# A change to a kernel

A Trainium2 kernel in Tile for eight cores. Each change is traced through the code before it is run; then its result is given, and at the end why.

## The inputs

From the reference program:

~~~python
D_MODEL = 2048
BATCH = 1
SEQ = 256
DEPTH = 1
GRID_W = 64
CTX_LEN = 256
EPS = 1e-6
N_MOD = 6
DN_HEADS = 8
DN_DK = 128
DN_DV = 128
DN_CONV = 5
DN_CHUNK = 64
MLA_HEADS = 8
MLA_Q_RANK = 512
MLA_KV_RANK = 256
MLA_NOPE = 128
MLA_ROPE = 64
MLA_V = 128
MLA_SCALE = (MLA_NOPE + MLA_ROPE) ** -0.5
Q_BLOCK = 128
ROPE_BASE = 10000.0
FN_GROUPS = 4
FN_GROUP_W = 256
N_BRANCH = 3
BRANCH_W = DN_HEADS * DN_DV
FF_HIDDEN = ((8 * D_MODEL + 3 * 256 - 1) // (3 * 256)) * 256
DN_QKV_W = DN_HEADS * (2 * DN_DK + DN_DV)
DN_Z_W = DN_HEADS * DN_DV
FN_W = FN_GROUPS * FN_GROUP_W
IN_SPLITS = (DN_QKV_W, DN_Z_W, 2 * DN_HEADS, 2 * DN_HEADS, MLA_Q_RANK, MLA_KV_RANK, MLA_ROPE, FN_W, N_BRANCH * D_MODEL)
N_IN = sum(IN_SPLITS)
kernel_name = "hybrid_dit_deltanet_fnet_mla"
_drawn_inputs = setup_float32
def setup_float32(seed: int = 0) -> dict:
    key = jax.random.key(0)
    ks = jax.random.split(key, 20)
    f32 = jnp.float32
    nrm = lambda k, shape, scale: jax.random.normal(k, shape, f32) * scale
    dt = jnp.exp(jax.random.uniform(ks[10], (DEPTH, 2, DN_HEADS), f32, minval=math.log(1e-3), maxval=math.log(1e-1)))
    return {
        "x": nrm(ks[0], (BATCH, SEQ, D_MODEL), 1.0),
        "c": nrm(ks[1], (BATCH, D_MODEL), 1.0),
        "ctx": nrm(ks[2], (BATCH, CTX_LEN, D_MODEL), 1.0),
        "c_ctx": nrm(ks[3], (D_MODEL,), 1.0),
        "w_ada": nrm(ks[4], (DEPTH, D_MODEL, N_MOD * D_MODEL), 0.5 * D_MODEL ** -0.5),
        "b_ada": nrm(ks[5], (DEPTH, N_MOD * D_MODEL), 0.02),
        "norm_g": 1.0 + nrm(ks[6], (DEPTH, 4, D_MODEL), 0.05),
        "w_in": nrm(ks[7], (DEPTH, D_MODEL, N_IN), D_MODEL ** -0.5),
        "dn_conv": nrm(ks[8], (DEPTH, DN_CONV, DN_QKV_W), DN_CONV ** -0.5),
        "dn_a_log": jnp.log(jax.random.uniform(ks[9], (DEPTH, 2, DN_HEADS), f32, minval=1.0, maxval=16.0)),
        "dn_dt_bias": dt + jnp.log(-jnp.expm1(-dt)),
        "dn_norm_g": 1.0 + nrm(ks[11], (DEPTH, DN_DV), 0.05),
        "mla_q_norm_g": 1.0 + nrm(ks[12], (DEPTH, MLA_Q_RANK), 0.05),
        "mla_kv_norm_g": 1.0 + nrm(ks[13], (DEPTH, MLA_KV_RANK), 0.05),
        "w_uq": nrm(ks[14], (DEPTH, MLA_Q_RANK, MLA_HEADS * (MLA_NOPE + MLA_ROPE)), MLA_Q_RANK ** -0.5),
        "w_ukv": nrm(ks[15], (DEPTH, MLA_KV_RANK, MLA_HEADS * (MLA_NOPE + MLA_V)), MLA_KV_RANK ** -0.5),
        "w_branch": nrm(ks[16], (DEPTH, N_BRANCH, BRANCH_W, D_MODEL), BRANCH_W ** -0.5),
        "w_out": nrm(ks[17], (DEPTH, D_MODEL, D_MODEL), D_MODEL ** -0.5),
        "w_ffn_in": nrm(ks[18], (DEPTH, D_MODEL, 2 * FF_HIDDEN), D_MODEL ** -0.5),
        "w_ffn_out": nrm(ks[19], (DEPTH, FF_HIDDEN, D_MODEL), FF_HIDDEN ** -0.5),
    }
def setup_float32(seed=0):
    import zlib
    import numpy as np
    out = dict(_drawn_inputs(seed))
    spreads = {}
    factors = {'dn_norm_g': 5.722, 'mla_q_norm_g': 8.0, 'mla_kv_norm_g': 8.0}
    for name, (base, spread) in spreads.items():
        noise = np.random.default_rng([zlib.crc32(name.encode()), seed]).standard_normal(out[name].shape)
        drawn = base * np.exp(spread * noise) if base else spread * noise
        out[name] = __import__('jax').numpy.asarray(drawn.astype(out[name].dtype))
    for name, factor in factors.items():
        out[name] = (out[name] * factor).astype(out[name].dtype)
    return out
def setup_inputs():
    return {k: jnp.asarray(v).astype(jnp.bfloat16) for k, v in setup_float32(0).items()}
~~~

## The kernel

This version passes the check below. Parts that the changes do not touch are left out, as marked.

~~~python
import math
import ml_dtypes
import numpy as np
import concourse.bass as bass
from concourse import mybir
BF = mybir.dt.bfloat16
F32 = mybir.dt.float32
AF = mybir.ActivationFunctionType
ALU = mybir.AluOpType
GRP = [list(range(8))]
EPS = 1e-6
NEG = -30000.0
MS = 108
def input_shard_spec():
    return {}
def _consts():
    i = np.arange(128)
    J, I = i[:, None], i[None, :]
    ident = np.eye(128)
    ones = np.ones((128, 128))
    tri = [(J <= I) * 1.0, (J >= I) * 1.0]
    mstrict = [np.where(J < I, 0.0, NEG), np.where(J > I, 0.0, NEG)]
# ... lines 23 to 26 left out
        same = (J // (2 * s)) == (I // (2 * s))
# ... lines 28 to 37 left out
        blk, off = k // 16, k % 16
        if blk in (0, 2):
# ... lines 40 to 57 left out
    C, S = np.cos(w) / 16.0, np.sin(w) / 16.0
# ... lines 59 to 87 left out
def kernel(tc, ins, outs):
# ... lines 89 to 93 left out
    NC = allc.shape[1]
    NEARLY = 256
    pid = nc.sync.partition_id()
    pida = nc.scalar.partition_id()
    V, A, T = nc.vector, nc.scalar, nc.tensor
    with tc.sbuf_pool(name="wp", bufs=1) as wp, tc.sbuf_pool(name="sb", bufs=1) as sb, \
            tc.psum_pool(name="ps", bufs=3) as pp, \
            tc.manual_schedule(engines={mybir.EngineType.SP}):
        def psD(shape, dt=F32, name="pd"):
            return pp.tile(shape, dt, name=name, tag="d", bufs=3)
        def psM(shape, dt=F32, name="pm"):
            return pp.tile(shape, dt, name=name, tag="m", bufs=2)
        def psF(shape, dt=F32, name="pf"):
            return pp.tile(shape, dt, name=name, tag="f", bufs=2)
        def st(shape, dt=BF, name="t", tag=None, bufs=1):
            return sb.tile(shape, dt, name=name, tag=tag or name, bufs=bufs)
        OVB, OVC, OVD, OVE = 52608, 68992, 93568, 109952
        def ov(shape, name, off, dt=BF):
            return wp.tile(shape, dt, name=name, offset=off)
        def acts(name):
            return tc.keep_in_program_order(A.preload_act_table_set(name)).ins
        LNEXP, SILU = "natural_log_exp_and_others", "silu_and_others"
        A.preload_act_table_set(LNEXP)
        wuq = ov([MS, 6, 256], "wuq", 142720)
        wkv = st([MS, 3, 256], name="wkv")
        gqk = st([MS, 9], name="gqk")
# ... lines 120 to 128 left out
        const = st([128, NC], name="const")
        def cst(n, a=0, b=None):
            o, w = off[n]
            return const[:, o + a:o + (w if b is None else b)]
        xc = st([128, 4, 256], name="xc")
        A.dma_start(out=cstg[0:16, :], in_=ins["c"][0].rearrange("(k f) -> k f", f=128))
        A.dma_start(out=cstg[16:32, :], in_=ins["c_ctx"].rearrange("(k f) -> k f", f=128))
        A.dma_start(out=const[:, 0:NEARLY], in_=c_dram[:, 0:NEARLY])
# ... lines 137 to 145 left out
        A.dma_start(out=stage[123:124, :], in_=ins["dn_norm_g"][:, :])
        ada01 = [ov([128, 16, 256], f"ada{s}", OVB + 8192 * s) for s in range(2)]
        def ada_src(s, k0, k1):
            return ins["w_ada"][0][k0 * 128:k1 * 128, bass.ds(pid * 256 + s * 2048, 256)].rearrange("(k p) c -> p k c", p=128)
        for s in range(2):
            for k0 in (0, 8):
                nc.sync.dma_start(out=ada01[s][:, k0:k0 + 8, :], in_=ada_src(s, k0, k0 + 8))
        win = ins["w_in"][0]
        def gate(dst, src):
            V.tensor_copy(dst, src)
        def wload(name, c0, n, o, ksplit=1, after=None):
            w = ov([128, 16, n], name, o)
            if after is not None:
                gate(w[0:1, 0:1, 0:2], after)
            kk = 16 // ksplit
            for q in range(ksplit):
                nc.sync.dma_start(out=w[:, q * kk:(q + 1) * kk, :],
                                  in_=win[q * kk * 128:(q + 1) * kk * 128, bass.ds(c0, n)].rearrange("(k p) c -> p k c", p=128))
            return w
        w_misc = wload("w_misc", 4096 + pid * MS, MS, 0)
        w_k = wload("w_k", pid * 128 + 1024, 128, 7552)
# ... lines 167 to 170 left out
        lqs = st([128, 1], F32, name="lqs")
# ... lines 172 to 174 left out
        one = st([128, 1], F32, name="one")
        V.memset(one[:], 1.0)
        ident, ones = cst("ident"), cst("ones")
        def rsqrt(out, in_, n, tmp, bias=None):
            A.activation(tmp, in_, AF.Ln, bias=epst[0:tmp.shape[0], :], scale=1.0 / n)
            A.activation(out, tmp, AF.Exp, bias=zero[0:tmp.shape[0], :] if bias is None else bias[0:tmp.shape[0], :], scale=-0.5)
        def sigm(out, in_, tmp):
            A.activation(tmp, in_, AF.Exp, scale=-1.0)
            A.activation(tmp, tmp, AF.Ln, bias=one[0:tmp.shape[0], :])
            A.activation(out, tmp, AF.Exp, scale=-1.0)
        def allgather(dst, src, pat="R p f -> S p R f"):
            with tc.collective(replica_groups=GRP, shared_outs=[dst], sems=1) as cc:
                n = cc.remote_dma_broadcast_einops(dst, src, remote_sem=cc.sems[0], repeat=pat)
                cc.wait_inc(cc.sems[0], n, acquire=[dst])
        cnt = [0]
        def evac(out, in_):
            cnt[0] += 1
            if cnt[0] % 2:
                A.copy(out, in_)
            else:
                V.tensor_copy(out, in_)
        ss = st([128, 4], F32, name="ss")
        for i in range(4):
            junk = st([128, 256], name="junk", tag="junk", bufs=2)
            V.scalar_tensor_tensor(junk[:], in0=xc[:, i, :], scalar=1.0, in1=xc[:, i, :], op0=ALU.mult, op1=ALU.mult, accum_out=ss[:, i:i + 1])
        ssa = st([128, 8, 4], F32, name="ssa")
        hTt = [ov([128, 8, 512], f"hT{t}", OVD + 8192 * t) for t in range(2)]
        misc = ov([MS, 8, 512], "misc", OVE)
        cps = psM([128, 32], BF, name="cps")
        T.transpose(cps[:], cstg[:], ident[0:32, 0:32])
# ... lines 205 to 211 left out
        vec = st([128, 128], F32, name="vec")
        def vecs(a, b):
            vps = psM([128, 128], BF, name="vps")
            T.transpose(vps[:], stage[:], ident)
            V.tensor_copy(vec[:, a:b], vps[:, a:b])
        vecs(32, 128)
        scv = sc[:].rearrange("p (a k) -> p k a", a=2)
        mps = psM([128, 2, 2, 2], name="mps")
        for s in range(2):
            for t in range(2):
                for k in range(16):
                    T.matmul(mps[:, s, t, :], lhsT=ada01[s][:, k, t * 128:(t + 1) * 128], rhs=scv[:, k, :], start=k == 0, stop=k == 15)
        bv = vec[:, 96:108].rearrange("p (t s) -> p s t", t=2)
        gv = vec[:, 32:40].rearrange("p (t n) -> p n t", t=2)
        smod = st([128, 2, 2], F32, name="smod")
        amod = st([128, 2, 2], F32, name="amod")
        ex = lambda ap: ap.unsqueeze(2).to_broadcast([128, 2, 2])
        V.tensor_tensor(smod[:], mps[:, 0], ex(bv[:, 0]), op=ALU.add)
        V.tensor_tensor(amod[:], mps[:, 1], ex(bv[:, 1]), op=ALU.add)
        V.scalar_tensor_tensor(amod[:], in0=amod[:], scalar=1.0, in1=ex(gv[:, 0]), op0=ALU.add, op1=ALU.mult)
        hsrc = ov([128, 2, 512], "hsrc", OVC + 20480)
        xsn = ov([128, 4, 256], "xsn", OVC + 22528)
        KO = [2 * r + t for t in range(2) for r in range(8)]
        def hT(k, a, b):
            return hTt[k % 2][:, k // 2, a:b]
        def proj(ps, w, a=0, b=512):
            for n, k in enumerate(KO):
                T.matmul(ps, lhsT=w[:, k, :], rhs=hT(k, a, b), start=n == 0, stop=n == 15)
        misc_s = st([MS, 512], name="misc_s")
        with tc.collective(replica_groups=GRP, shared_outs=[ssa[:], hTt[0][:], hTt[1][:], misc[:]], sems=4) as cc:
            ccx = [cc]
            def bcast(i, dst, src, cc=None):
                cc = cc or ccx[0]
                n = cc.remote_dma_broadcast_einops(dst, src, remote_sem=cc.sems[i], repeat="R p f -> S p R f")
                cc.wait_inc(cc.sems[i], n, acquire=[dst])
            bcast(0, ssa[:], ss[:])
            sst = st([128, 4], F32, name="sst")
            V.tensor_reduce(sst[:], ssa[:].rearrange("p r f -> p f r"), axis=mybir.AxisListType.X, op=ALU.add)
            r0 = st([128, 4], F32, name="r0")
            r0t = st([128, 4], F32, name="r0t")
            rsqrt(r0[:], sst[:], 2048, r0t[:])
            for i in range(4):
                V.tensor_scalar(xsn[:, i, :], xc[:, i, :], r0[:, i:i + 1], None, op0=ALU.mult)
            for t in range(2):
                tp = psD([128, 4, 128], BF, name="tp")
                for i in range(4):
                    T.transpose(tp[:, i, :], xsn[:, i, t * 128:(t + 1) * 128], ident)
                A.activation(hsrc[:, t, 0:256], tp[:, 0:2, :].rearrange("p i f -> p (i f)"), AF.Identity, bias=smod[:, t, 1:2], scale=amod[:, t, 1:2])
                V.tensor_scalar(hsrc[:, t, 256:512], tp[:, 2:4, :].rearrange("p i f -> p (i f)"), amod[:, t, 0:1], smod[:, t, 0:1], op0=ALU.mult, op1=ALU.add)
                bcast(1 + t, hTt[t][:], hsrc[:, t, :])
            w_q = wload("w_q", pid * 128, 128, 3456, after=hsrc[0:1, 1:2, 300:302])
            w_v = wload("w_v", pid * 128 + 2048, 128, 11648)
            mp = psM([MS, 512], name="mp")
            proj(mp[:], w_misc)
            last_act = A.copy(misc_s[:], mp[:])
            bcast(3, misc[:], misc_s[:])
        g2 = misc[0:1, 0:1, 0:2]
        gate(const[0:1, NEARLY:NEARLY + 2], misc[0:1, 0, 0:2])
        nc.sync.dma_start(out=const[:, NEARLY:], in_=c_dram[:, NEARLY:])
        selba = st([32, 4], name="selba")
# ... lines 272 to 298 left out
        ada25 = []
        def ada_load(s):
            t_ = ov([128, 16, 256], f"ada{s + 2}", OVB + 8192 * (s % 2))
            nc.sync.dma_start(out=t_[:, 0:8, :], in_=ada_src(s + 2, 0, 8))
            nc.sync.dma_start(out=t_[:, 8:16, :], in_=ada_src(s + 2, 8, 16))
            ada25.append(t_)
        ada_load(0)
        ada_load(1)
        w_g = [wload(f"w_g{b}", pid * 256 + 5984 + b * 2048, 256, 28032 + 8192 * b, ksplit=2) for b in range(3)]
        def m2(s0, m2p):
            for s in (s0, s0 + 1):
                for t in range(2):
                    for k in range(16):
                        T.matmul(m2p[:, s - s0, t:t + 1], lhsT=ada25[s][:, k, t * 128:(t + 1) * 128], rhs=scv[:, k, 0:1], start=k == 0, stop=k == 15)
            V.tensor_tensor(m2s[:, s0:s0 + 2, :], m2p[:], bv[:, 2 + s0:4 + s0, :], op=ALU.add)
        m2s = st([128, 4, 2], F32, name="m2s")
        act = {}
        nrm = {}
        def qkv(j, w):
            qp = psM([128, 512], name="qp")
            proj(qp[:], w)
            acc = ov([128, 2, 256], f"acc{j}", 134528 + 2048 * (j % 2), F32)
            pv = qp[:].rearrange("p (a t) -> p a t", a=2)
            cw = lambda tap: vec[:, 108 + 5 * j + tap:109 + 5 * j + tap]
            A.activation(acc[:], pv, AF.Copy, scale=cw(2))
            for tap in (1, 3, 0, 4):
                sft = tap - 2
                lo, hi = max(0, -sft), 256 - max(0, sft)
                V.scalar_tensor_tensor(acc[:, :, lo:hi], in0=pv[:, :, lo + sft:hi + sft], scalar=cw(tap), in1=acc[:, :, lo:hi], op0=ALU.mult, op1=ALU.add)
            sg_ = ov([128, 512], f"sg_{j}", 138624, F32)
            av = acc[:].rearrange("p a t -> p (a t)")
            sigm(sg_[:], av, sg_[:])
            a_ = st([128, 512], name=f"act{j}")
            V.tensor_tensor(a_[:], av, sg_[:], op=ALU.mult)
            act[j] = a_
            if j < 2:
                sq = st([128, 512], name="sq", tag="sq", bufs=2)
                V.tensor_tensor(sq[:], a_[:], a_[:], op=ALU.mult)
                sp_ = psD([128, 512], name="sp_")
                T.matmul(sp_[:], lhsT=ones, rhs=sq[:], start=True, stop=True)
                rn = ov([128, 512], f"rn{j}", 140672, F32)
                rsqrt(rn[:], sp_[:], 1.0, rn[:], bias=lqs if j == 0 else None)
                n_ = st([128, 512], name=f"nrm{j}")
                V.tensor_tensor(n_[:], a_[:], rn[:], op=ALU.mult)
                nrm[j] = n_
        def totok(src, dst):
            tp = psD([128, 4, 128], BF, name="tp2")
            for c in range(4):
                T.transpose(tp[:, c, :], src[:, c * 128:(c + 1) * 128], ident)
            evac(dst[:], tp[:])
        ktok = ov([128, 4, 128], "ktok", 118144)
        vtok = ov([128, 4, 128], "vtok", 119168)
        qkv(1, w_k)
        kT = nrm[1]
        bps = psD([128, 4, 4], name="bps")
        for c in range(4):
            T.matmul(bps[:, c, :], lhsT=misc[0:32, 0, c * 128:(c + 1) * 128], rhs=selba[:], start=True, stop=True)
        y8 = st([128, 4, 4], F32, name="y8")
        V.tensor_scalar(y8[:, :, 0:2], bps[:, :, 0:2], -1.0, None, op0=ALU.mult)
        V.tensor_tensor(y8[:, :, 2:4], bps[:, :, 2:4], dtb[:].unsqueeze(1).to_broadcast([128, 4, 2]), op=ALU.add)
        ab = st([128, 4, 4], F32, name="ab")
        A.activation(ab[:], y8[:], AF.Abs)
        A.activation(ab[:], ab[:], AF.Exp, scale=-1.0)
        A.activation(ab[:], ab[:], AF.Ln, bias=one[:])
        sp8 = st([128, 4, 4], F32, name="sp8")
        V.scalar_tensor_tensor(sp8[:], in0=y8[:], scalar=0.0, in1=ab[:], op0=ALU.max, op1=ALU.add)
        ea = st([128, 2], F32, name="ea")
        A.activation(ea[:], alog[:], AF.Exp)
        gbf = st([128, 4, 2], name="gbf")
        V.scalar_tensor_tensor(gbf[:], in0=sp8[:, :, 2:4], scalar=-1.0, in1=ea[:].unsqueeze(1).to_broadcast([128, 4, 2]), op0=ALU.mult, op1=ALU.mult)
        lnb = st([128, 4, 2], name="lnb")
        V.tensor_scalar(lnb[:], sp8[:, :, 0:2], -1.0, None, op0=ALU.mult)
# ... lines 371 to 382 left out
        kdec = st([128, 4, 2], F32, name="kdec")
        V.tensor_tensor(kdec[:], gps[:, 1], ngc[:], op=ALU.add)
        A.activation(kdec[:], kdec[:], AF.Exp)
        egl = st([128, 4, 2], F32, name="egl")
        A.activation(egl[:], gps[:, 1], AF.Exp)
        AT = ov([128, 2, 4, 128], "AT", OVC + 6144)
        gk = psD([128, 4, 128], name="gk")
        for c in range(4):
            kc = kT[:, c * 128:(c + 1) * 128]
            T.matmul(gk[:, c, :], lhsT=kc, rhs=kc, start=True, stop=True)
        for d in range(2):
            rb = psD([128, 4, 128], name="rb")
            tri = cst("tri", d * 128, d * 128 + 128)
            msk = cst("ms", d * 128, d * 128 + 128)
            for c in range(4):
                T.matmul(rb[:, c, :], lhsT=gbf[:, c, d:d + 1].to_broadcast([128, 128]), rhs=tri, start=True, stop=False)
                T.matmul(rb[:, c, :], lhsT=lnb[:, c, d:d + 1].to_broadcast([128, 128]), rhs=ident, start=False, stop=False)
                T.matmul(rb[:, c, :], lhsT=ident, rhs=msk, start=False, stop=True)
            e1 = st([128, 4, 128], name="e1", tag="kA", bufs=4)
            for c in range(4):
                A.activation(e1[:, c, :], rb[:, c, :], AF.Exp, bias=ngc[:, c, d:d + 1])
            V.tensor_tensor(AT[:, d], gk[:], e1[:], op=ALU.mult)
        totok(kT, ktok)
        qkv(0, w_q)
        qkv(2, w_v)
        qT, vT = nrm[0], act[2]
        totok(vT, vtok)
        lvm0 = cst("lev0").rearrange("p (d i) -> p d i", d=2)
        lvm = cst("lev").rearrange("p (l d i) -> p l d i", l=6, d=2)
        b0 = ov([128, 2, 4, 128], "BT0", OVC + 10240)
        V.tensor_tensor(b0[:], AT[:], lvm0.unsqueeze(2).to_broadcast([128, 2, 4, 128]), op=ALU.mult)
        TT = ov([128, 2, 4, 128], "TT", OVC + 12288)
        idb = ident.unsqueeze(1).unsqueeze(1).to_broadcast([128, 2, 4, 128])
        V.tensor_tensor(TT[:], idb, b0[:], op=ALU.subtract)
        Tm = ov([128, 2, 4, 128], "Tm", OVC + 14336)
        for d in range(2):
# ... lines 419 to 421 left out
            A.copy(Tm[:, d], tp[:])
        def cols(ap, s, par):
            return ap.rearrange("p c (n two s) -> p (c n) two s", two=2, s=s)[:, :, par, :]
        def cols1(ap, s, par):
            return ap.rearrange("p (n two s) -> p n two s", two=2, s=s)[:, :, par, :]
        for l in range(1, 7):
# ... lines 428 to 455 left out
        for dst, src, scl in ((Kb, ktok, bege), (Vb, vtok, beta), (Kd, ktok, kdec)):
            V.tensor_tensor(dst[:], src[:].unsqueeze(2).to_broadcast([128, 4, 2, 128]), scl[:].unsqueeze(3).to_broadcast([128, 4, 2, 128]), op=ALU.mult)
        QKT = ov([128, 2, 2, 128], "QKT", 120192)
# ... lines 459 to 486 left out
        opt = pp.tile([128, 2, 128], F32, name="opt", tag="o", bufs=1)
# ... lines 488 to 491 left out
        S = [None, None]
# ... lines 493 to 520 left out
        m2(0, psF([128, 2, 2], name="m2p"))
# ... lines 522 to 545 left out
        for c in range(2):
            V.scalar_tensor_tensor(ydn[:, c * 128:(c + 1) * 128], in0=ops[c], scalar=vec[:, 123:124], in1=rz[:, c * 128:(c + 1) * 128], op0=ALU.mult, op1=ALU.mult)
        yfm = st([128, 2, 256], name="yfm")
        wq_r = wuq[:]
        for r in range(6):
            V.tensor_scalar(wuq[:, r, 0:192], wuq[:, r, 0:192], gqk[:, r:r + 1], None, op0=ALU.mult)
        for r in range(3):
            V.tensor_scalar(wkv[:, r, :], wkv[:, r, :], gqk[:, 6 + r:7 + r], None, op0=ALU.mult)
        for blk in range(4):
            sblk, sgn = (blk + 1, -1.0) if blk in (0, 2) else (blk - 1, 1.0)
            V.tensor_scalar(wuq[:, :, 192 + blk * 16:208 + blk * 16], wuq[:, :, 128 + sblk * 16:144 + sblk * 16], sgn, None, op0=ALU.mult)
        sqq = ov([MS, 6, 256], "sqq", 0)
        sqk = ov([MS, 3, 512], "sqk", 3072)
        V.tensor_tensor(sqq[:], misc[:, 0:6, 256:512], misc[:, 0:6, 256:512], op=ALU.mult)
        V.tensor_tensor(sqk[:], misc[:, 5:8, :], misc[:, 5:8, :], op=ALU.mult)
        rqp = psM([128, 256], name="rqp")
        for r in range(6):
            T.matmul(rqp[:], lhsT=cst("mq", r, r + 1)[0:MS].to_broadcast([MS, 128]), rhs=sqq[:, r, :], start=r == 0, stop=r == 5)
        rql = ov([128, 256], "rql", 10240, F32)
        rq = ov([128, 256], "rq", 11264, F32)
        rsqrt(rq[:], rqp[:], 512, rql[:], bias=lsc)
        rkp = psM([128, 512], name="rkp")
        for r in range(3):
# ... lines 569 to 632 left out
        U = st([128, 2, 256], name="U")
# ... lines 634 to 652 left out
        with tc.collective(replica_groups=GRP, shared_outs=[yfm_a[:], ydn_a[:]], sems=2) as cc:
# ... lines 654 to 657 left out
        for b in range(3):
            gp = psF([128, 2, 256], name="gp")
            for ct in range(2):
                for n, k in enumerate(KO):
                    T.matmul(gp[:, ct, :], lhsT=w_g[b][:, k, ct * 128:(ct + 1) * 128], rhs=hT(k, 256, 512), start=n == 0, stop=n == 15)
            evac(tg[:, b], gp[:])
        m2(2, psF([128, 2, 2], name="m2q"))
        fmv = st([128, 4, 2], F32, name="fmv")
        V.tensor_tensor(fmv[:, 0, :], m2s[:, 0, :], gv[:, 1], op=ALU.mult)
        V.tensor_copy(fmv[:, 1, :], m2s[:, 1, :])
        V.scalar_tensor_tensor(fmv[:, 2, :], in0=m2s[:, 2, :], scalar=1.0, in1=gv[:, 2], op0=ALU.add, op1=ALU.mult)
        V.tensor_tensor(fmv[:, 3, :], m2s[:, 3, :], gv[:, 3], op=ALU.mult)
        idf = ov([128, 128], "idf", OVC + 21504, F32)
        V.tensor_copy(idf[:], ident)
        onf = ov([128, 128], "onf", OVC + 22016, F32)
        V.tensor_copy(onf[:], ones)
        rows = st([128, 4, 256], F32, name="rows")
        for q2 in range(2):
            rwp = psF([128, 2, 256], name="rwp")
            for q in range(2):
                for t in range(2):
                    dg = ov([128, 128], f"dg{q2}{q}{t}", OVC + 22528 + 512 * t, F32)
                    V.tensor_scalar(dg[:], idf[:], fmv[:, 2 * q2 + q, t:t + 1], None, op0=ALU.mult)
                    T.matmul(rwp[:, q, t * 128:(t + 1) * 128], lhsT=onf[:], rhs=dg[:], start=True, stop=True)
            evac(rows[:, 2 * q2:2 * q2 + 2, :], rwp[:])
        gm1r, s3r, a3r, gm5r = (rows[:, q, :] for q in range(4))
        acts(SILU)
        tc.keep_in_program_order(A.activation(tg[:], tg[:], AF.Tanh, scale=0.5))
        acts(LNEXP)
        V.tensor_scalar(tg[:], tg[:], 0.5, 0.5, op0=ALU.mult, op1=ALU.add)
        wfi = []
        for q in range(8):
# ... lines 690 to 706 left out
        for b in (1, 2, 0):
            for ct in range(2):
# ... lines 709 to 714 left out
                if b == 1:
                    acc2[ct] = mm_
                elif b == 2:
                    V.tensor_tensor(acc2[ct][:], acc2[ct][:], mm_[:], op=ALU.add)
                else:
                    last_mo = V.tensor_tensor(mo[ct][:], acc2[ct][:], mm_[:], op=ALU.add)
                    bcast(ct, m_a[ct][:], mo[ct][:])
        Y = [psM([128, 256], name=f"Y{tt}") for tt in range(2)]
        for ct in range(2):
            for tt in range(2):
                for r in range(8):
                    T.matmul(Y[tt][:], lhsT=m_a[ct][:, r, tt * 128:(tt + 1) * 128], rhs=wo[:, 2 * r + ct, :], start=ct + r == 0, stop=ct + r == 8)
        stt = st([128, 2, 3], F32, name="stt")
        yg, ya, xa = [], [], []
        for tt in range(2):
            xo = xc[:, 2 + tt, :]
            xa_ = st([128, 256], F32, name="xa", tag="xa", bufs=2)
            V.tensor_tensor(xa_[:], xo, a3r, op=ALU.mult)
            xa.append(xa_)
        for tt in range(2):
            xo = xc[:, 2 + tt, :]
            junk = st([128, 256], name="junk", tag="junk", bufs=2)
            A.activation(junk[:], Y[tt][:], AF.Square, accum_out=stt[:, tt, 0:1])
            yg_ = ov([128, 256], f"yg{tt}", OVE + 1024 * tt, F32)
            V.tensor_tensor(yg_[:], Y[tt][:], gm1r, op=ALU.mult)
            junk2 = st([128, 256], name="junk", tag="junk", bufs=2)
            V.scalar_tensor_tensor(junk2[:], in0=yg_[:], scalar=1.0, in1=xo, op0=ALU.mult, op1=ALU.mult, accum_out=stt[:, tt, 1:2])
            junk3 = st([128, 256], name="junk", tag="junk", bufs=2)
            A.activation(junk3[:], yg_[:], AF.Square, accum_out=stt[:, tt, 2:3])
            yg.append(yg_)
        bcast(2, sta[:], stt[:].rearrange("p a b -> p (a b)"))
        for tt in range(2):
            ya_ = ov([128, 256], f"ya{tt}", OVE + 4096 + 1024 * tt, F32)
            V.tensor_tensor(ya_[:], yg[tt][:], a3r, op=ALU.mult)
            ya.append(ya_)
        SS = st([128, 2, 3], F32, name="SS")
        V.tensor_reduce(SS[:].rearrange("p a b -> p (a b)"), sta[:].rearrange("p r f -> p f r"), axis=mybir.AxisListType.X, op=ALU.add)
# ... lines 752 to 766 left out
        for tt in range(2):
# ... lines 768 to 770 left out
        for ct in range(2):
            tp = psF([128, 2, 128], BF, name="tph")
            for tt in range(2):
                T.transpose(tp[:, tt, :], h2[:, tt, ct * 128:(ct + 1) * 128], ident)
            if ct:
                A.copy(h2s[:, ct, :], tp[:].rearrange("p a b -> p (a b)"))
            else:
                V.tensor_copy(h2s[:, ct, :], tp[:].rearrange("p a b -> p (a b)"))
            bcast(3 + ct, h2a[ct][:], h2s[:, ct, :])
        cc5.__exit__(None, None, None)
        for tt in range(2):
            x1_ = ov([128, 256], f"x1_{tt}", OVE + 6144 + 1024 * tt, F32)
            V.scalar_tensor_tensor(x1_[:], in0=yg[tt][:], scalar=r1[:, tt:tt + 1], in1=xc[:, 2 + tt, :], op0=ALU.mult, op1=ALU.add)
            x1.append(x1_)
        wmx = ov([128, 16, 128], "wmx", 142720)
        with tc.issue_after(last_mo.ins):
            for q in range(8):
                V.tensor_copy(wmx[:, 2 * q:2 * q + 2, :].rearrange("p k (g c) -> p k g c", g=2), wfi[q][:, :, :, 640:704])
# ... lines 789 to 822 left out
        Y2 = [psM([128, 256], name=f"Z{tt}") for tt in range(2)]
        def ffo(tt, js, start, stop):
            for j in js:
                kp = 64 if j == 5 else 128
                for r in range(8):
                    T.matmul(Y2[tt][:], lhsT=hid_a[j][0:kp, r, tt * 128:(tt + 1) * 128], rhs=wfo[0:kp, r, j, :],
                             start=start and j == js[0] and r == 0, stop=stop and j == js[-1] and r == 7)
        with tc.manual_schedule(engines={mybir.EngineType.PE}):
            ffo(0, (5, 0, 1, 2, 3, 4), True, True)
            ffo(1, (5, 0, 1, 2, 3, 4), True, True)
        s5a = [st([128, 8, 1], F32, name=f"s5a{tt}") for tt in range(2)]
        fin = [ov([128, 8, 256], f"fin{tt}", OVB + 4096 * tt) for tt in range(2)]
        with tc.collective(replica_groups=GRP, shared_outs=[s5a[0][:], fin[0][:], s5a[1][:], fin[1][:]], sems=4) as cc:
            ccx[0] = cc
            for tt in range(2):
                s5 = st([128, 1], F32, name="s5", tag="s5", bufs=2)
                junk = st([128, 256], name="junk", tag="junk", bufs=2)
                A.activation(junk[:], Y2[tt][:], AF.Square, accum_out=s5[:])
                bcast(2 * tt, s5a[tt][:], s5[:])
                yg_ = ov([128, 256], f"yh{tt}", OVE + 2048 + 1024 * tt, F32)
# ... lines 843 to 852 left out
~~~

## The check

Each version is built for the chip and then run in the instruction-level simulator with its race detector on. The run must end, and the outputs must be finite and agree with the reference within bounds. A version can fail by a data race, a semaphore race, a deadlock, NaN or inf, wrong values, a read of memory that it has not written, or a refusal by the build. The simulator fills memory that was never written with NaN and refuses most reads of bytes that still belong to an earlier tile. Tile gives a tile its slot at its first write; tiles of one tag take their slots in the order in which the code first writes them, while other ready work may be reordered; a deadlock over slots is found when the kernel is built.

## Change 1, to the kernel above

~~~diff
--- before.py
+++ after.py
@@ -95,7 +95,8 @@
     NEARLY = 256
     pid = nc.sync.partition_id()
     pida = nc.scalar.partition_id()
-    V, A, T = nc.vector, nc.scalar, nc.tensor
+    V, A, T, G = nc.vector, nc.scalar, nc.tensor, nc.gpsimd
+    DVE = mybir.EngineType.DVE
     with tc.sbuf_pool(name="wp", bufs=1) as wp, tc.sbuf_pool(name="sb", bufs=1) as sb, \
             tc.psum_pool(name="ps", bufs=3) as pp, \
             tc.manual_schedule(engines={mybir.EngineType.SP}):
@@ -152,7 +153,7 @@
                 nc.sync.dma_start(out=ada01[s][:, k0:k0 + 8, :], in_=ada_src(s, k0, k0 + 8))
         win = ins["w_in"][0]
         def gate(dst, src):
-            V.tensor_copy(dst, src)
+            G.tensor_copy(dst, src)
         def wload(name, c0, n, o, ksplit=1, after=None):
             w = ov([128, 16, n], name, o)
             if after is not None:
@@ -193,6 +194,8 @@
                 A.copy(out, in_)
             else:
                 V.tensor_copy(out, in_)
+        start_order = tc.manual_schedule(engines={DVE})
+        start_order.__enter__()
         ss = st([128, 4], F32, name="ss")
         for i in range(4):
             junk = st([128, 256], name="junk", tag="junk", bufs=2)
@@ -216,19 +219,6 @@
             V.tensor_copy(vec[:, a:b], vps[:, a:b])
         vecs(32, 128)
         scv = sc[:].rearrange("p (a k) -> p k a", a=2)
-        mps = psM([128, 2, 2, 2], name="mps")
-        for s in range(2):
-            for t in range(2):
-                for k in range(16):
-                    T.matmul(mps[:, s, t, :], lhsT=ada01[s][:, k, t * 128:(t + 1) * 128], rhs=scv[:, k, :], start=k == 0, stop=k == 15)
-        bv = vec[:, 96:108].rearrange("p (t s) -> p s t", t=2)
-        gv = vec[:, 32:40].rearrange("p (t n) -> p n t", t=2)
-        smod = st([128, 2, 2], F32, name="smod")
-        amod = st([128, 2, 2], F32, name="amod")
-        ex = lambda ap: ap.unsqueeze(2).to_broadcast([128, 2, 2])
-        V.tensor_tensor(smod[:], mps[:, 0], ex(bv[:, 0]), op=ALU.add)
-        V.tensor_tensor(amod[:], mps[:, 1], ex(bv[:, 1]), op=ALU.add)
-        V.scalar_tensor_tensor(amod[:], in0=amod[:], scalar=1.0, in1=ex(gv[:, 0]), op0=ALU.add, op1=ALU.mult)
         hsrc = ov([128, 2, 512], "hsrc", OVC + 20480)
         xsn = ov([128, 4, 256], "xsn", OVC + 22528)
         KO = [2 * r + t for t in range(2) for r in range(8)]
@@ -252,17 +242,39 @@
             rsqrt(r0[:], sst[:], 2048, r0t[:])
             for i in range(4):
                 V.tensor_scalar(xsn[:, i, :], xc[:, i, :], r0[:, i:i + 1], None, op0=ALU.mult)
+            tps = []
             for t in range(2):
                 tp = psD([128, 4, 128], BF, name="tp")
                 for i in range(4):
                     T.transpose(tp[:, i, :], xsn[:, i, t * 128:(t + 1) * 128], ident)
+                tps.append(tp)
+            mps = psM([128, 2, 2, 2], name="mps")
+            for s in range(2):
+                for t in range(2):
+                    for k in range(16):
+                        T.matmul(mps[:, s, t, :], lhsT=ada01[s][:, k, t * 128:(t + 1) * 128], rhs=scv[:, k, :], start=k == 0, stop=k == 15)
+            bv = vec[:, 96:108].rearrange("p (t s) -> p s t", t=2)
+            gv = vec[:, 32:40].rearrange("p (t n) -> p n t", t=2)
+            smod = st([128, 2, 2], F32, name="smod")
+            amod = st([128, 2, 2], F32, name="amod")
+            ex = lambda ap: ap.unsqueeze(2).to_broadcast([128, 2, 2])
+            V.tensor_tensor(smod[:], mps[:, 0], ex(bv[:, 0]), op=ALU.add)
+            V.tensor_tensor(amod[:], mps[:, 1], ex(bv[:, 1]), op=ALU.add)
+            V.scalar_tensor_tensor(amod[:], in0=amod[:], scalar=1.0, in1=ex(gv[:, 0]), op0=ALU.add, op1=ALU.mult)
+            for t in range(2):
+                tp = tps[t]
                 A.activation(hsrc[:, t, 0:256], tp[:, 0:2, :].rearrange("p i f -> p (i f)"), AF.Identity, bias=smod[:, t, 1:2], scale=amod[:, t, 1:2])
                 V.tensor_scalar(hsrc[:, t, 256:512], tp[:, 2:4, :].rearrange("p i f -> p (i f)"), amod[:, t, 0:1], smod[:, t, 0:1], op0=ALU.mult, op1=ALU.add)
                 bcast(1 + t, hTt[t][:], hsrc[:, t, :])
+            start_order.__exit__(None, None, None)
             w_q = wload("w_q", pid * 128, 128, 3456, after=hsrc[0:1, 1:2, 300:302])
             w_v = wload("w_v", pid * 128 + 2048, 128, 11648)
             mp = psM([MS, 512], name="mp")
-            proj(mp[:], w_misc)
+            kp = psM([128, 512], name="kp")
+            for half in range(2):
+                for ps, w in ((mp[:], w_misc), (kp[:], w_k)):
+                    for n, k in enumerate(KO[8 * half:8 * half + 8]):
+                        T.matmul(ps, lhsT=w[:, k, :], rhs=hT(k, 0, 512), start=half + n == 0, stop=half * 8 + n == 15)
             last_act = A.copy(misc_s[:], mp[:])
             bcast(3, misc[:], misc_s[:])
         g2 = misc[0:1, 0:1, 0:2]
@@ -314,33 +326,36 @@
         m2s = st([128, 4, 2], F32, name="m2s")
         act = {}
         nrm = {}
-        def qkv(j, w):
-            qp = psM([128, 512], name="qp")
-            proj(qp[:], w)
-            acc = ov([128, 2, 256], f"acc{j}", 134528 + 2048 * (j % 2), F32)
-            pv = qp[:].rearrange("p (a t) -> p a t", a=2)
-            cw = lambda tap: vec[:, 108 + 5 * j + tap:109 + 5 * j + tap]
-            A.activation(acc[:], pv, AF.Copy, scale=cw(2))
-            for tap in (1, 3, 0, 4):
+        qps_, accs, sgs, nrms = {1: kp}, {}, {}, {}
+        def qkv_mm(j, w):
+            qps_[j] = psF([128, 512], name="qp")
+            proj(qps_[j][:], w)
+        def tap0(j):
+            accs[j] = ov([128, 2, 256], f"acc{j}", OVC + 18432 if j == 2 else 134528 + 2048 * j, F32)
+            A.activation(accs[j][:], qps_[j][:].rearrange("p (a t) -> p a t", a=2), AF.Copy, scale=vec[:, 110 + 5 * j:111 + 5 * j])
+        def taps(j, *ts):
+            pv, acc = qps_[j][:].rearrange("p (a t) -> p a t", a=2), accs[j]
+            for tap in ts:
                 sft = tap - 2
                 lo, hi = max(0, -sft), 256 - max(0, sft)
-                V.scalar_tensor_tensor(acc[:, :, lo:hi], in0=pv[:, :, lo + sft:hi + sft], scalar=cw(tap), in1=acc[:, :, lo:hi], op0=ALU.mult, op1=ALU.add)
-            sg_ = ov([128, 512], f"sg_{j}", 138624, F32)
-            av = acc[:].rearrange("p a t -> p (a t)")
-            sigm(sg_[:], av, sg_[:])
-            a_ = st([128, 512], name=f"act{j}")
-            V.tensor_tensor(a_[:], av, sg_[:], op=ALU.mult)
-            act[j] = a_
-            if j < 2:
-                sq = st([128, 512], name="sq", tag="sq", bufs=2)
-                V.tensor_tensor(sq[:], a_[:], a_[:], op=ALU.mult)
-                sp_ = psD([128, 512], name="sp_")
-                T.matmul(sp_[:], lhsT=ones, rhs=sq[:], start=True, stop=True)
-                rn = ov([128, 512], f"rn{j}", 140672, F32)
-                rsqrt(rn[:], sp_[:], 1.0, rn[:], bias=lqs if j == 0 else None)
-                n_ = st([128, 512], name=f"nrm{j}")
-                V.tensor_tensor(n_[:], a_[:], rn[:], op=ALU.mult)
-                nrm[j] = n_
+                V.scalar_tensor_tensor(acc[:, :, lo:hi], in0=pv[:, :, lo + sft:hi + sft], scalar=vec[:, 108 + 5 * j + tap:109 + 5 * j + tap],
+                                       in1=acc[:, :, lo:hi], op0=ALU.mult, op1=ALU.add)
+        def sig(j):
+            sgs[j] = ov([128, 512], f"sg_{j}", 138624, F32)
+            sigm(sgs[j][:], accs[j][:].rearrange("p a t -> p (a t)"), sgs[j][:])
+        def silu(j):
+            act[j] = st([128, 512], name=f"act{j}")
+            V.tensor_tensor(act[j][:], accs[j][:].rearrange("p a t -> p (a t)"), sgs[j][:], op=ALU.mult)
+        def l2a(j):
+            sq = st([128, 512], name="sq", tag="sq", bufs=2)
+            V.tensor_tensor(sq[:], act[j][:], act[j][:], op=ALU.mult)
+            sp_ = psD([128, 512], name="sp_")
+            T.matmul(sp_[:], lhsT=ones, rhs=sq[:], start=True, stop=True)
+            nrms[j] = ov([128, 512], f"rn{j}", 140672, F32)
+            rsqrt(nrms[j][:], sp_[:], 1.0, nrms[j][:], bias=lqs if j == 0 else None)
+        def l2b(j):
+            nrm[j] = st([128, 512], name=f"nrm{j}")
+            V.tensor_tensor(nrm[j][:], act[j][:], nrms[j][:], op=ALU.mult)
         def totok(src, dst):
             tp = psD([128, 4, 128], BF, name="tp2")
             for c in range(4):
@@ -348,8 +363,12 @@
             evac(dst[:], tp[:])
         ktok = ov([128, 4, 128], "ktok", 118144)
         vtok = ov([128, 4, 128], "vtok", 119168)
-        qkv(1, w_k)
-        kT = nrm[1]
+        qkv_mm(0, w_q)
+        qkv_order = tc.manual_schedule(engines={DVE})
+        qkv_order.__enter__()
+        tap0(1)
+        taps(1, 1, 3, 0, 4)
+        sig(1)
         bps = psD([128, 4, 4], name="bps")
         for c in range(4):
             T.matmul(bps[:, c, :], lhsT=misc[0:32, 0, c * 128:(c + 1) * 128], rhs=selba[:], start=True, stop=True)
@@ -360,6 +379,8 @@
         A.activation(ab[:], y8[:], AF.Abs)
         A.activation(ab[:], ab[:], AF.Exp, scale=-1.0)
         A.activation(ab[:], ab[:], AF.Ln, bias=one[:])
+        tap0(0)
+        taps(0, 1)
         sp8 = st([128, 4, 4], F32, name="sp8")
         V.scalar_tensor_tensor(sp8[:], in0=y8[:], scalar=0.0, in1=ab[:], op0=ALU.max, op1=ALU.add)
         ea = st([128, 2], F32, name="ea")
@@ -385,6 +406,12 @@
         A.activation(kdec[:], kdec[:], AF.Exp)
         egl = st([128, 4, 2], F32, name="egl")
         A.activation(egl[:], gps[:, 1], AF.Exp)
+        silu(1)
+        l2a(1)
+        qkv_mm(2, w_v)
+        taps(0, 3, 0, 4)
+        l2b(1)
+        kT = nrm[1]
         AT = ov([128, 2, 4, 128], "AT", OVC + 6144)
         gk = psD([128, 4, 128], name="gk")
         for c in range(4):
@@ -402,10 +429,18 @@
             for c in range(4):
                 A.activation(e1[:, c, :], rb[:, c, :], AF.Exp, bias=ngc[:, c, d:d + 1])
             V.tensor_tensor(AT[:, d], gk[:], e1[:], op=ALU.mult)
+        sig(0)
+        tap0(2)
+        taps(2, 1, 3)
+        silu(0)
+        l2a(0)
+        taps(2, 0, 4)
+        sig(2)
+        l2b(0)
+        silu(2)
+        qT, vT = nrm[0], act[2]
+        qkv_order.__exit__(None, None, None)
         totok(kT, ktok)
-        qkv(0, w_q)
-        qkv(2, w_v)
-        qT, vT = nrm[0], act[2]
         totok(vT, vtok)
         lvm0 = cst("lev0").rearrange("p (d i) -> p d i", d=2)
         lvm = cst("lev").rearrange("p (l d i) -> p l d i", l=6, d=2)
@@ -548,16 +583,16 @@
         yfm = st([128, 2, 256], name="yfm")
         wq_r = wuq[:]
         for r in range(6):
-            V.tensor_scalar(wuq[:, r, 0:192], wuq[:, r, 0:192], gqk[:, r:r + 1], None, op0=ALU.mult)
+            G.tensor_scalar(wuq[:, r, 0:192], wuq[:, r, 0:192], gqk[:, r:r + 1], None, op0=ALU.mult)
         for r in range(3):
-            V.tensor_scalar(wkv[:, r, :], wkv[:, r, :], gqk[:, 6 + r:7 + r], None, op0=ALU.mult)
+            G.tensor_scalar(wkv[:, r, :], wkv[:, r, :], gqk[:, 6 + r:7 + r], None, op0=ALU.mult)
         for blk in range(4):
             sblk, sgn = (blk + 1, -1.0) if blk in (0, 2) else (blk - 1, 1.0)
-            V.tensor_scalar(wuq[:, :, 192 + blk * 16:208 + blk * 16], wuq[:, :, 128 + sblk * 16:144 + sblk * 16], sgn, None, op0=ALU.mult)
+            G.tensor_scalar(wuq[:, :, 192 + blk * 16:208 + blk * 16], wuq[:, :, 128 + sblk * 16:144 + sblk * 16], sgn, None, op0=ALU.mult)
         sqq = ov([MS, 6, 256], "sqq", 0)
         sqk = ov([MS, 3, 512], "sqk", 3072)
-        V.tensor_tensor(sqq[:], misc[:, 0:6, 256:512], misc[:, 0:6, 256:512], op=ALU.mult)
-        V.tensor_tensor(sqk[:], misc[:, 5:8, :], misc[:, 5:8, :], op=ALU.mult)
+        G.tensor_tensor(sqq[:], misc[:, 0:6, 256:512], misc[:, 0:6, 256:512], op=ALU.mult)
+        G.tensor_tensor(sqk[:], misc[:, 5:8, :], misc[:, 5:8, :], op=ALU.mult)
         rqp = psM([128, 256], name="rqp")
         for r in range(6):
             T.matmul(rqp[:], lhsT=cst("mq", r, r + 1)[0:MS].to_broadcast([MS, 128]), rhs=sqq[:, r, :], start=r == 0, stop=r == 5)
@@ -661,26 +696,6 @@
                 for n, k in enumerate(KO):
                     T.matmul(gp[:, ct, :], lhsT=w_g[b][:, k, ct * 128:(ct + 1) * 128], rhs=hT(k, 256, 512), start=n == 0, stop=n == 15)
             evac(tg[:, b], gp[:])
-        m2(2, psF([128, 2, 2], name="m2q"))
-        fmv = st([128, 4, 2], F32, name="fmv")
-        V.tensor_tensor(fmv[:, 0, :], m2s[:, 0, :], gv[:, 1], op=ALU.mult)
-        V.tensor_copy(fmv[:, 1, :], m2s[:, 1, :])
-        V.scalar_tensor_tensor(fmv[:, 2, :], in0=m2s[:, 2, :], scalar=1.0, in1=gv[:, 2], op0=ALU.add, op1=ALU.mult)
-        V.tensor_tensor(fmv[:, 3, :], m2s[:, 3, :], gv[:, 3], op=ALU.mult)
-        idf = ov([128, 128], "idf", OVC + 21504, F32)
-        V.tensor_copy(idf[:], ident)
-        onf = ov([128, 128], "onf", OVC + 22016, F32)
-        V.tensor_copy(onf[:], ones)
-        rows = st([128, 4, 256], F32, name="rows")
-        for q2 in range(2):
-            rwp = psF([128, 2, 256], name="rwp")
-            for q in range(2):
-                for t in range(2):
-                    dg = ov([128, 128], f"dg{q2}{q}{t}", OVC + 22528 + 512 * t, F32)
-                    V.tensor_scalar(dg[:], idf[:], fmv[:, 2 * q2 + q, t:t + 1], None, op0=ALU.mult)
-                    T.matmul(rwp[:, q, t * 128:(t + 1) * 128], lhsT=onf[:], rhs=dg[:], start=True, stop=True)
-            evac(rows[:, 2 * q2:2 * q2 + 2, :], rwp[:])
-        gm1r, s3r, a3r, gm5r = (rows[:, q, :] for q in range(4))
         acts(SILU)
         tc.keep_in_program_order(A.activation(tg[:], tg[:], AF.Tanh, scale=0.5))
         acts(LNEXP)
@@ -719,28 +734,53 @@
                 else:
                     last_mo = V.tensor_tensor(mo[ct][:], acc2[ct][:], mm_[:], op=ALU.add)
                     bcast(ct, m_a[ct][:], mo[ct][:])
+        m2(2, psF([128, 2, 2], name="m2q"))
+        fmv = st([128, 4, 2], F32, name="fmv")
+        V.tensor_tensor(fmv[:, 0, :], m2s[:, 0, :], gv[:, 1], op=ALU.mult)
+        V.tensor_copy(fmv[:, 1, :], m2s[:, 1, :])
+        V.scalar_tensor_tensor(fmv[:, 2, :], in0=m2s[:, 2, :], scalar=1.0, in1=gv[:, 2], op0=ALU.add, op1=ALU.mult)
+        V.tensor_tensor(fmv[:, 3, :], m2s[:, 3, :], gv[:, 3], op=ALU.mult)
+        idf = ov([128, 128], "idf", OVD + 12288, F32)
+        V.tensor_copy(idf[:], ident)
+        onf = ov([128, 128], "onf", OVD + 12800, F32)
+        V.tensor_copy(onf[:], ones)
+        rows = st([128, 4, 256], F32, name="rows")
+        for q2 in range(2):
+            rwp = psF([128, 2, 256], name="rwp")
+            for q in range(2):
+                for t in range(2):
+                    dg = ov([128, 128], f"dg{q2}{q}{t}", OVD + 13312 + 512 * t, F32)
+                    V.tensor_scalar(dg[:], idf[:], fmv[:, 2 * q2 + q, t:t + 1], None, op0=ALU.mult)
+                    T.matmul(rwp[:, q, t * 128:(t + 1) * 128], lhsT=onf[:], rhs=dg[:], start=True, stop=True)
+            evac(rows[:, 2 * q2:2 * q2 + 2, :], rwp[:])
+        gm1r, s3r, a3r, gm5r = (rows[:, q, :] for q in range(4))
+        xa, xg = [], []
+        for tt in range(2):
+            xo = xc[:, 2 + tt, :]
+            xa_ = st([128, 256], F32, name="xa", tag="xa", bufs=2)
+            V.tensor_tensor(xa_[:], xo, a3r, op=ALU.mult)
+            xa.append(xa_)
+            xg_ = st([128, 256], F32, name="xg", tag="xg", bufs=2)
+            V.tensor_tensor(xg_[:], xo, gm1r, op=ALU.mult)
+            xg.append(xg_)
         Y = [psM([128, 256], name=f"Y{tt}") for tt in range(2)]
         for ct in range(2):
             for tt in range(2):
                 for r in range(8):
                     T.matmul(Y[tt][:], lhsT=m_a[ct][:, r, tt * 128:(tt + 1) * 128], rhs=wo[:, 2 * r + ct, :], start=ct + r == 0, stop=ct + r == 8)
         stt = st([128, 2, 3], F32, name="stt")
-        yg, ya, xa = [], [], []
+        yg, ya = [], []
+        tail_order = tc.manual_schedule(engines={DVE})
+        tail_order.__enter__()
         for tt in range(2):
-            xo = xc[:, 2 + tt, :]
-            xa_ = st([128, 256], F32, name="xa", tag="xa", bufs=2)
-            V.tensor_tensor(xa_[:], xo, a3r, op=ALU.mult)
-            xa.append(xa_)
-        for tt in range(2):
-            xo = xc[:, 2 + tt, :]
             junk = st([128, 256], name="junk", tag="junk", bufs=2)
             A.activation(junk[:], Y[tt][:], AF.Square, accum_out=stt[:, tt, 0:1])
             yg_ = ov([128, 256], f"yg{tt}", OVE + 1024 * tt, F32)
             V.tensor_tensor(yg_[:], Y[tt][:], gm1r, op=ALU.mult)
-            junk2 = st([128, 256], name="junk", tag="junk", bufs=2)
-            V.scalar_tensor_tensor(junk2[:], in0=yg_[:], scalar=1.0, in1=xo, op0=ALU.mult, op1=ALU.mult, accum_out=stt[:, tt, 1:2])
             junk3 = st([128, 256], name="junk", tag="junk", bufs=2)
             A.activation(junk3[:], yg_[:], AF.Square, accum_out=stt[:, tt, 2:3])
+            junk2 = st([128, 256], F32, name="junkv", tag="junkv", bufs=1)
+            V.scalar_tensor_tensor(junk2[:], in0=Y[tt][:], scalar=1.0, in1=xg[tt][:], op0=ALU.mult, op1=ALU.mult, accum_out=stt[:, tt, 1:2])
             yg.append(yg_)
         bcast(2, sta[:], stt[:].rearrange("p a b -> p (a b)"))
         for tt in range(2):
@@ -772,12 +812,13 @@
             tp = psF([128, 2, 128], BF, name="tph")
             for tt in range(2):
                 T.transpose(tp[:, tt, :], h2[:, tt, ct * 128:(ct + 1) * 128], ident)
-            if ct:
+            if not ct:
                 A.copy(h2s[:, ct, :], tp[:].rearrange("p a b -> p (a b)"))
             else:
                 V.tensor_copy(h2s[:, ct, :], tp[:].rearrange("p a b -> p (a b)"))
             bcast(3 + ct, h2a[ct][:], h2s[:, ct, :])
         cc5.__exit__(None, None, None)
+        tail_order.__exit__(None, None, None)
         for tt in range(2):
             x1_ = ov([128, 256], f"x1_{tt}", OVE + 6144 + 1024 * tt, F32)
             V.scalar_tensor_tensor(x1_[:], in0=yg[tt][:], scalar=r1[:, tt:tt + 1], in1=xc[:, 2 + tt, :], op0=ALU.mult, op1=ALU.add)
@@ -832,7 +873,8 @@
             ffo(1, (5, 0, 1, 2, 3, 4), True, True)
         s5a = [st([128, 8, 1], F32, name=f"s5a{tt}") for tt in range(2)]
         fin = [ov([128, 8, 256], f"fin{tt}", OVB + 4096 * tt) for tt in range(2)]
-        with tc.collective(replica_groups=GRP, shared_outs=[s5a[0][:], fin[0][:], s5a[1][:], fin[1][:]], sems=4) as cc:
+        with tc.collective(replica_groups=GRP, shared_outs=[s5a[0][:], fin[0][:], s5a[1][:], fin[1][:]], sems=4) as cc, \
+                tc.manual_schedule(engines={DVE}):
             ccx[0] = cc
             for tt in range(2):
                 s5 = st([128, 1], F32, name="s5", tag="s5", bufs=2)
~~~

### Trace

1. Hunks in diff order.
   - New names `G` and `DVE`.
   - `gate` moves from VectorE to GpSimd.
   - `start_order` puts VectorE in program order from `ss` to the second `hsrc` write.
   - `mps`, `smod`, `amod`, `bv`, `gv` move behind the `tp` transposes (tags "m" and "d").
   - `kp` is a new "m" tile beside `mp`, with split projections.
   - `qkv` is cut into phases; q and v projections use tag "f"; `acc2` moves to OVC+18432.
   - `qkv_order` covers these phases; q and v run before `totok(kT, ktok)`.
   - `wuq`, `wkv`, `sqq`, `sqk` work goes to GpSimd.
   - `m2(2)` through `rows` moves behind the branch loop; `idf`, `onf`, `dg` move to OVD+12288 and up.
   - New `xg` (2 x 1024 B) and `junkv` (1024 B); the `stt` column 1 product is regrouped.
   - `tail_order` is added, the `h2s` copy engines swap, and the last collective gets VectorE order.

2. Can GpSimd perform `gate`? The visible calls use `hsrc[0:1, 1:2, 300:302]` and `misc[0:1, 0, 0:2]`, both from `wp` in SBUF, with destinations `w_q` and `const` in SBUF. No PSUM operand appears. The following DMA writes the same bytes, so Tile still orders it behind the copy. Calls in omitted lines cannot be checked.

3. Do the moved `mps` names arrive in time? `smod` and the finished `amod` are first read by the `hsrc` activation, after all three VectorE writes. `scv` and `vec` precede the collective. `gv` and `bv` remain function-scope names for `m2` and `fmv`. `ada01` is now read later; `ada2` and `ada3` overlay the same OVB bytes, but their DMAs are written after `mps` in the code. Reads precede the overlays.

4. Slots of tag "d" at the start: `tp` t=0 and `tp` t=1 are both live while `mps` runs, two of three. Tag "m" order is `cps`, `vps`, `mps`, `mp`, `kp` over two slots. `mps` takes the slot of `cps`, `mp` that of `vps` after its copy, and `kp` that of `mps` after `amod`'s inputs are read. Under `start_order` the `mps` readers come before anything needing `kp`. No cycle.

5. Accumulation flags of the split projection. At half=0, n=0, `start` is true for `mp` and then for `kp`. At half=0, n=7 both flags are false; at half=1, n=0, `start=half + n == 0` is false; at half=1, n=7, `half * 8 + n` is 15 and `stop` holds. `KO[0:8]` is even k, `KO[8:16]` odd k, so all sixteen are covered. The two interleaved groups could clear each other's bits only in a shared bank: the Trainium skill's PSUM page says a first matmul clears the whole 2 KiB bank on its quadrants. Each [.., 512] fp32 tile fills one bank, so they are separate.

6. `kp` stays live until `taps(1, 1, 3, 0, 4)`. Tag "m" then has one circulating slot, that of `mp`, freed by the copy to `misc_s`. A sequential user in the omitted lines fits; two simultaneous ones would not. Those lines are not printed.

7. Tag "f" in the qkv phase: `qp` 0 is first, `qp` 2 second, two slots. Their readers are `tap0` and `taps` for 0 and 2, all inside `qkv_order`. `m2p` and later users are written afterwards.

8. Tag "d" in the qkv phase: `bps`, possibly `gps`, `sp_`(1), `gk`, `rb`(0), `rb`(1), `sp_`(0). `gk` is held until the second `AT` product. If `gps` is here, `sp_`(1) takes the third slot, `gk` the slot freed by `y8`, `rb`(0) that freed by `kdec` and `egl`, `rb`(1) that freed by the Ln of `rsqrt`. `sp_`(0) needs an `rb` or `gk` release, both before `silu(0)` in VectorE order. Is any VectorE instruction made to wait for a later one? `l2b(1)` waits for ScalarE on `sp_`(1), whose `sq` precedes it; `AT` waits for `nrm[1]`, which also precedes it. It closes.

9. Overlays of the phases. `sg_1` (138624, 2048 B) is last read by `silu(1)`, before `sig(0)`; `sg_0` by `silu(0)`, before `sig(2)`. `rn1` at 140672 is read by `l2b(1)`, before `l2a(0)`, and ends at 142720 where `wuq` begins. `acc0` is 134528 to 136576 and `acc1` 136576 to 138624. `acc2` is OVC+18432 to OVC+20480, ending where `hsrc` starts; `Tm` ends at OVC+16384. Tiles in omitted lines there cannot be placed.

10. Tap arithmetic: `vec[:, 110 + 5 * j]` equals the old `cw(2)`, 108+5j+2. For j=0 the taps run 1, then 3, 0, 4; for j=2, 1, 3, then 0, 4. The order is unchanged. `kT` is now set after `l2b(1)`, and its first printed read is the `gk` loop. `qT` and `vT` are set before `totok(vT, vtok)`.

11. GpSimd arithmetic: `wuq`, `wkv`, `gqk`, `misc`, `sqq`, `sqk` are SBUF. The rotation reads columns 128 to 192 of the same partitions written by the preceding scaling, so no other Q7 core's partitions are involved, and Tile adds waits. `gqk` is a bf16 [MS,1] scalar; the VectorE page allows bf16 there, while for GpSimd the Trainium skill does not say. A build refusal remains an unclosed possibility.

12. `idf` at OVD+12288, `onf` at +12800, `dg` at +13312 and +13824, end +14336: inside `hTt[1]` (OVD+8192 to +16384). Its last printed reads are the gate matmuls with `hT(k, 256, 512)`, earlier in code. Could a collective output opened earlier, such as `h2a`, own these bytes? `cc5`'s opening and those offsets are omitted. The four `dg` names per t share an offset, but each is released by its matmul before the next write.

13. `m2(2)` after the branch loop: `ada25[2]` and `[3]` must still be intact. Their loads and any later overlay at OVB are omitted; the printed overlay, `fin`, comes much later. PE is not in manual order, so `m2` can run once its loads arrive and `m2q` gets its tag "f" slot, after the tag "f" tiles that the code writes before it.

14. Tail: `Y * (xo * gm1r)` equals the former `(Y * gm1r) * xo`. `xg` and `xa` are written before use, two slots each. `junkv` is fp32, has one slot and no reader, so its second write waits only for the first. `stt` has all columns written before `bcast(2, ...)`. `Y[tt]` is read by ScalarE and VectorE; Tile serialises the bank. `yg` still exists for `ya` and `x1`.

15. Context exits: `start_order` exits inside a collective entered after it, and `cc5` exits before `tail_order`. Correction to a purely nested reading: these are not last-in-first-out. No printed line makes that a fault. Space grows by 3072 B in `sb`; its total cannot be formed.

16. No printed line yields a race, an early read or a slot cycle. The riskiest new access is `idf` over `hTt[1]`, closed on printed lines by the gate loop preceding it; the residual risks are unseen offsets and GpSimd's bf16 scalar. A pass is forecast, with deadlock at build as the chief alternative.

Verdict before the run: it passes the check (chance of passing: 70 in 100).

### Result

The version passed the check.

## Why change 1 passed

A near version deadlocked:

~~~text
concourse.bass_interp.DeadlockException: Deadlock detected!
Tile acc2_538 (needed by I-539, InstActivation from kernel.py::335) is waiting for a slot of tag 'offset=134528 bytes=2048 bufs=1 align_bytes=32' of pool 'wp' (bufs=1); all of that tag's slots are held by acc0_431.
Tile wb1_1010 (needed by I-1011, InstDMACopy from kernel.py::562) is waiting for a slot of tag 'offset=126336 bytes=4096 bufs=1 align_bytes=32' of pool 'wp' (bufs=1); live tiles on the bytes of that tag's free slots: xsl2_118, xsl3_119.
If the tiles on a line above must be live at the same time, raise bufs= for their tag or give some of them another tag.
[cut]
~~~

From that version to this one:

~~~diff
--- before.py
+++ after.py
@@ -332,5 +332,5 @@
             proj(qps_[j][:], w)
         def tap0(j):
-            accs[j] = ov([128, 2, 256], f"acc{j}", 134528 + 2048 * (j % 2), F32)
+            accs[j] = ov([128, 2, 256], f"acc{j}", OVC + 18432 if j == 2 else 134528 + 2048 * j, F32)
             A.activation(accs[j][:], qps_[j][:].rearrange("p (a t) -> p a t", a=2), AF.Copy, scale=vec[:, 110 + 5 * j:111 + 5 * j])
         def taps(j, *ts):
@@ -741,7 +741,7 @@
         V.scalar_tensor_tensor(fmv[:, 2, :], in0=m2s[:, 2, :], scalar=1.0, in1=gv[:, 2], op0=ALU.add, op1=ALU.mult)
         V.tensor_tensor(fmv[:, 3, :], m2s[:, 3, :], gv[:, 3], op=ALU.mult)
-        idf = ov([128, 128], "idf", OVC + 21504, F32)
+        idf = ov([128, 128], "idf", OVD + 12288, F32)
         V.tensor_copy(idf[:], ident)
-        onf = ov([128, 128], "onf", OVC + 22016, F32)
+        onf = ov([128, 128], "onf", OVD + 12800, F32)
         V.tensor_copy(onf[:], ones)
         rows = st([128, 4, 256], F32, name="rows")
@@ -750,5 +750,5 @@
             for q in range(2):
                 for t in range(2):
-                    dg = ov([128, 128], f"dg{q2}{q}{t}", OVC + 22528 + 512 * t, F32)
+                    dg = ov([128, 128], f"dg{q2}{q}{t}", OVD + 13312 + 512 * t, F32)
                     V.tensor_scalar(dg[:], idf[:], fmv[:, 2 * q2 + q, t:t + 1], None, op0=ALU.mult)
                     T.matmul(rwp[:, q, t * 128:(t + 1) * 128], lhsT=onf[:], rhs=dg[:], start=True, stop=True)
~~~

The place most easily broken is the reuse of conv accumulator bytes under the forced VectorE order. Within `qkv_order` the code writes `tap0(2)`, then `taps(2, 1, 3)`, then `silu(0)`. The last reader of `acc0` is `silu(0)`, which multiplies `accs[0]`. In the near version `134528 + 2048 * (j % 2)` puts `acc2` at 134528, the bytes of `acc0`. `acc2` then waits for `silu(0)`; `silu(0)` stands behind `taps(2, 1, 3)` on VectorE; those taps need `acc2`. The message names this pair: `acc2_538` waits for the slot at offset=134528 held by `acc0_431`. The `wb1_1010` line is likely a consequence of the stopped schedule; the message does not show its link.

The passing line, `OVC + 18432 if j == 2 else 134528 + 2048 * j`, gives `acc2` its own 2048 bytes, ending where `hsrc` begins. The other lines that differ move `idf`, `onf` and `dg`; the printed part of the message names none of them, and they have no part in the `acc0` wait. The rule, from the terms of the check and the message: a tile gets its slot at first write, so where all of that tag's slots are held, the held tile's last reader must not sit behind the new tile's users in an enforced order. The original kernel shared the offset safely because `qkv(0, w_q)` wrote all readers of `acc0` before `qkv(2, w_v)`. Nothing from the near version reaches a chip.

The trace in hindsight. The forecast was right. Step 9 came nearest: it counts `acc2`'s new bytes correctly, but never says `acc0` is still live at `tap0(2)`. Step 8 asks the right question, whether VectorE waits for a later instruction, only about tag "d". Step 16 names `idf` riskiest and so misses the accumulator.

A false phrase, in step 8: "both before `silu(0)` in VectorE order". The `rb` tiles are released by the ScalarE Exp into `e1`; only `gk` is released on VectorE. The conclusion stands, since the `AT` products follow that Exp.

Steps 6, 9, 12, 13 and 15 lean on left-out lines. The pass settles for the build and simulator the doubts of step 11 (bf16 scalar on GpSimd), 12 and 15; the chip is not run.

To carry over. When phases are interleaved under a manual engine order, check for each shared offset that the old tile's last reader comes before the new tile's first user in that order.
